# A change to a kernel

A Trainium2 kernel in raw Bass. Each change is traced through the code before it is run; then its result is given, and at the end why.

## The inputs

From the reference program:

~~~python
D_MODEL = 1024
BATCH = 1
SEQ = 256
DEPTH = 1
DN_HEADS = 4
DN_HEAD_DIM = 128
DN_WIDTH = DN_HEADS * DN_HEAD_DIM
DN_CONV = 4
DN_CHUNK = 64
MB_HEADS = 8
MB_HEAD_DIM = 64
MB_WIDTH = MB_HEADS * MB_HEAD_DIM
MB_BLOCK = 256
MB_TOPK = 3
MB_QCHUNK = 32
N_BRANCH = 2
IN_COLS = 4 * DN_WIDTH + 2 * DN_HEADS + 4 * MB_WIDTH + N_BRANCH * D_MODEL
NORM_EPS = 1e-6
LRU_W = 256
LRU_BLOCKS = 4
LRU_BLOCK_W = LRU_W // LRU_BLOCKS
LRU_C = 8.0
CONV_W = 4
MLSTM_HEADS = 4
MLSTM_HEAD_DIM = 64
MLSTM_W = MLSTM_HEADS * MLSTM_HEAD_DIM
MLSTM_CHUNK = 64
SB_HEADS = 4
SB_HEAD_DIM = 64
SB_W = SB_HEADS * SB_HEAD_DIM
SB_BLOCK = 128
FF = ((8 * D_MODEL // 3 + 255) // 256) * 256
EPS = 1e-6
SPLIT_SIZES = (LRU_W, LRU_W, 2 * MLSTM_W, MLSTM_W, MLSTM_W, MLSTM_HEADS, MLSTM_HEADS,
               SB_W, SB_W, SB_W, D_MODEL, D_MODEL, D_MODEL)
IN_COLS_2 = sum(SPLIT_SIZES)
GRID_W = 64
N_MEM = 256
HEAD_DIM = 64
NA_HEADS = 6
NA_WIDTH = NA_HEADS * HEAD_DIM
NA_WIN_ROWS = 8
NA_WIN_COLS = 16
def setup_inputs(seed=0):
    out = dict(first_inputs(seed))
    for name, value in second_inputs(seed + 1).items():
        if name != "x":
            out[name + "_2"] = value
    for name, value in third_inputs(seed + 2).items():
        if name != "x":
            out[name + "_3"] = value
    return out
def setup_inputs(seed=0):
    import zlib
    import numpy as np
    out = dict(_drawn_inputs(seed))
    spreads = {}
    factors = {'g_pre': 3.109,
     'g_post': 3.6,
     'dn_norm_g': 3.835,
     'norm_mix_g_2': 2.998,
     'lru_ba_2': 8.0,
     'lru_bx_2': 8.0,
     'mlstm_ig_b_2': 31.297,
     'norm_mix_g_3': 3.825,
     'norm_mem_g_3': 26.001,
     'na_rpb_3': 35.48,
     'rw_mu_w_3': 33.098,
     'rw_w2_3': 8.598,
     'rw_a0_3': 3.324,
     'rw_k_k_3': 43.4,
     'rw_k_a_3': 4.801,
     'rw_ln_g_3': 45.096,
     'rw_ln_b_3': 43.984,
     'norm_ffn_g_3': 23.167,
     'norm_final_g_3': 8.112,
     'norm_ffn_g_2': 5.696}
    for name, (base, spread) in spreads.items():
        noise = np.random.default_rng([zlib.crc32(name.encode()), seed]).standard_normal(out[name].shape)
        drawn = base * np.exp(spread * noise) if base else spread * noise
        out[name] = jnp.asarray(drawn.astype(out[name].dtype))
    for name, factor in factors.items():
        out[name] = (out[name] * factor).astype(out[name].dtype)
    return out
~~~

## The kernel

This version passes the check below. Parts that the changes do not touch are left out, as marked.

~~~python
from collections import Counter
from contextlib import ExitStack
import concourse.bass as bass
from concourse import mybir
import numpy as np
F32 = mybir.dt.float32
ALU = mybir.AluOpType
ACT = mybir.ActivationFunctionType
AX_X = mybir.AxisListType.X
P = 128
S = 256
TT = S // P
D = 1024
DC = D // P
BANK = 512
TILE = 512
RING = 6
SLOT = DC * TILE
# ... lines 19 to 34 left out
EXP, CAP, EFF = 16, 2 * S // 16, 2 * D
# ... lines 36 to 81 left out
    at, places = 0, {}
# ... lines 83 to 86 left out
PARAM_ROWS = {
# ... lines 88 to 104 left out
class Chip:
    def __init__(self, nc, ctx, ins):
        self.nc, self.ins = nc, ins
# ... lines 108 to 111 left out
        self.ring = sb("ring", RING * SLOT)
# ... lines 113 to 127 left out
        self.ps = ctx.enter_context(nc.psum_tensor("ps", [P, 8, BANK], F32))
# ... lines 129 to 134 left out
        self.w_landed = [sem(f"w_landed{u}") for u in range(RING)]
        self.tile_done = [sem(f"tile_done{u}") for u in range(RING)]
        self.psum_free = [sem(f"psum_free{u}") for u in range(2)]
        self.tiles = [0] * RING
# ... lines 139 to 145 left out
        self.count = {"products": 0, "vectors": 0, "activations": 0, "pools": 0, "loads": 0}
# ... lines 147 to 165 left out
        at = TT * 3840 - (of - n) * DC * S
# ... lines 167 to 170 left out
    def slot(self, slot, width):
        return self.ring[:, slot * SLOT:(slot + 1) * SLOT].rearrange("p (c n) -> p c n", n=width)
    def const(self, name):
        at, n = self.places[name]
        return self.constants[:, at:at + n]
    def col(self, name, n=0):
        group, row, _, _, _ = PARAM_ROWS[name]
# ... lines 178 to 185 left out
        self.k, self.at, self.end = k, first_slot * SLOT, RING * SLOT
# ... lines 187 to 195 left out
def issue(k, sp, loads):
    for slot, before, dst, src in loads:
        sp.wait_ge(k.tile_done[slot], before + 1)
        sp.dma_start(dst, src).then_inc(k.w_landed[slot], 16)
# ... lines 200 to 206 left out
class Stream:
# ... lines 208 to 210 left out
            n = part["tiles"]
# ... lines 212 to 226 left out
    def ahead(self):
# ... lines 228 to 233 left out
def project(k, hT, stream, narrow=None, vector=None, between=None, sync=None, gpsimd=None, ahead=()):
# ... lines 235 to 247 left out
    def _(sp):
# ... lines 249 to 251 left out
        for n, part in enumerate(stream.parts):
            beside(n, "sync", sp)
            def load(i, u, slot):
                dst, src = stream.tile(part, 2 * i + u, slot)
                sp.wait_ge(k.tile_done[slot], i + (part["start"][slot] + 1))
                sp.dma_start(dst, src).then_inc(k.w_landed[slot], 16)
            each_tile(sp, part["tiles"], part["first_slot"], load, skip=part["skip"])
        issue(k, sp, ahead)
    @block.tensor
    def _(pe):
        k.wait_finished(pe, "vector", "scalar", "gpsimd")
        for index, part in enumerate(stream.parts):
            if narrow and index == 1:
                w, out, n, landed = narrow
                pe.wait_ge(k.late_landed, landed)
# ... lines 267 to 274 left out
            def multiply(i, u, slot):
                wt = k.ring[:, slot * SLOT:(slot + 1) * SLOT].rearrange("p (c n) -> p c n", n=TILE)
                pe.wait_ge(k.w_landed[slot], i * 16 + 16 * (part["start"][slot] + 1))
# ... lines 278 to 289 left out
                last.then_inc(k.tile_done[slot], 1)
            each_tile(pe, part["tiles"], part["first_slot"], multiply)
# ... lines 292 to 294 left out
    def _(act):
        k.wait_finished(act, "tensor", "vector", "gpsimd")
        for index, part in enumerate(stream.parts):
# ... lines 298 to 302 left out
            def copy(i, u, slot):
                act.wait_ge(k.tile_done[slot], i + (part["start"][slot] + 2))
# ... lines 305 to 308 left out
            each_tile(act, part["tiles"], part["first_slot"], copy)
# ... lines 310 to 325 left out
    first, n = part["first_slot"], part["tiles"]
    for slot, m in ((first, (n + 1) // 2), (1 - first, n // 2)):
# ... lines 328 to 347 left out
def tok_part(k, w, col, width, tiles, rows, at, func=ACT.Copy):
    return {"w": columns(w, col, width), "width": width, "tiles": tiles, "channel_major": False,
            "out": to_tok(k, rows, at, width), "func": func}
def gate_part(k, w, col, tiles, gate, chunk=0):
# ... lines 352 to 354 left out
class Merge:
# ... lines 356 to 365 left out
        for half in range(2):
# ... lines 367 to 372 left out
        self.before = self.STEPS if earlier else Counter()
# ... lines 374 to 380 left out
    def wait_out(self, k, engine, t, h):
        if (t, h) == (1, 1):
            slot, before = self.out[1]
            engine.wait_ge(k.tile_done[slot], before + 2)
        else:
            engine.wait_ge(self.out_done, self.before["out_done"] + 2 * t + h + 1)
def branch_products(k, pe, m):
    nc = k.nc
    for i, (p, b) in enumerate(m.order):
        br = m.branches[b]
        if p == 0:
            if "landed" in br:
                pe.wait_ge(br["landed"], 16)
            else:
                pe.wait_ge(k.w_landed[br["slot"]], 16 * (br["before"] + 1))
# ... lines 396 to 402 left out
        if m.ends_tile(p, b):
            last.then_inc(k.tile_done[br["slot"]], 1)
        else:
            last.then_inc(m.branch_done, 1)
def merge_branches(k, dve, m):
    nc = k.nc
    done = 0
    for i, (p, b) in enumerate(m.order):
        br = m.branches[b]
        pair = slice(2 * p, 2 * p + 2)
        if m.ends_tile(p, b):
            dve.wait_ge(k.tile_done[br["slot"]], br["before"] + 2)
# ... lines 415 to 419 left out
        if b == 0:
            nc.vector.tensor_tensor(m.mixed[:, pair, :], sums, gate, ALU.mult).then_inc(m.branch_read, 1)
# ... lines 422 to 429 left out
def output_product(k, pe, m, t, h, c):
    if (t, h) == (0, 0) and c % 2 == 0:
        pe.wait_ge(m.merged, m.before["merged"] + c // 2 + 1)
    slot, before = m.out[c // 4]
    if (t, h) == (0, 0) and c % 4 == 0:
        pe.wait_ge(k.w_landed[slot], 16 * (before + 1))
    product = k.nc.tensor.matmul(k.ps[:, 4 + 2 * t + h, :], m.mixed[:, c, t * P:(t + 1) * P], k.slot(slot, D)[:, c % 4, h * BANK:(h + 1) * BANK],
                                 start=c == 0, stop=c == DC - 1)
    if (t, h) == (1, 1) and c % 4 == 3:
        product.then_inc(k.tile_done[slot], 1)
# ... lines 440 to 444 left out
        last = k.nc.tensor.transpose(k.ps[:, 4 + 2 * t + c // 4, c % 4 * P:(c % 4 + 1) * P], m.rows[:, t, c * P:(c + 1) * P], k.const("ident"))
# ... lines 446 to 450 left out
        last = k.nc.scalar.activation(k.hT[:, c, t * P:(t + 1) * P], k.ps[:, 4 + 2 * t, c * P:(c + 1) * P], ACT.Copy, scale=gain(c))
# ... lines 452 to 455 left out
        last = k.nc.vector.tensor_scalar(k.hT[:, c, t * P:(t + 1) * P], k.ps[:, 5 + 2 * t, (c - DC // 2) * P:(c - DC // 2 + 1) * P], gain(c), None, ALU.mult)
# ... lines 457 to 459 left out
        self.sums, self.half, self.root, self.rstd = [k.stat[:, 8 * n:8 * n + 8] for n in range(4)]
# ... lines 461 to 464 left out
def first_merge(k, m, tiles, ahead):
# ... lines 466 to 482 left out
        issue(k, sp, [tile["load"] for tile in tiles])
# ... lines 484 to 486 left out
    def _(pe):
# ... lines 488 to 507 left out
        for tile in tiles:
            pe.wait_ge(k.w_landed[tile["slot"]], 16 * (tile["before"] + 1))
# ... lines 510 to 518 left out
        project_rows(mixed_tile, 2, 1, range(DC)).then_inc(k.tile_done[mixed_tile["slot"]], 1)
        project_rows(narrow_tile, 3, 1, range(DC)).then_inc(k.tile_done[narrow_tile["slot"]], 1)
# ... lines 521 to 543 left out
    def _(act):
# ... lines 545 to 568 left out
        for t in range(TT):
            if t == 0:
                act.wait_ge(first_done, 1)
            else:
                act.wait_ge(k.tile_done[mixed_tile["slot"]], mixed_tile["before"] + 2)
# ... lines 574 to 576 left out
            else:
                act.wait_ge(k.tile_done[narrow_tile["slot"]], narrow_tile["before"] + 2)
# ... lines 579 to 610 left out
class GateFill:
    UNITS = 2
    def __init__(self, k, name, tiles, first_slot=None):
        self.tiles, self.loads = [], []
# ... lines 615 to 623 left out
    def products(self, k, pe):
        for i, (slot, before, gate) in enumerate(self.tiles):
            pe.wait_ge(k.w_landed[slot], 16 * (before + 1))
            w = k.slot(slot, TILE)
            for n in range(TILE // P):
# ... lines 629 to 631 left out
                for c in range(DC):
# ... lines 633 to 636 left out
                    elif c == DC - 1 and n == 3:
                        product.then_inc(k.tile_done[slot], 1)
                    yield
    def copy(self, k, act, unit):
        slot, before, gate = self.tiles[unit // 2]
        if unit % 2 == 0:
            act.wait_ge(self.done, unit // 2 + 1)
        else:
            act.wait_ge(k.tile_done[slot], before + 2)
        pair = slice(unit % 2 * 2, unit % 2 * 2 + 2)
        k.nc.scalar.activation(gate[:, pair, :], k.ps[:, unit % 4, :].rearrange("p (c s) -> p c s", s=S), ACT.Sigmoid).then_inc(self.read, 1)
# ... lines 648 to 656 left out
        before = 4 * (n - 1)
# ... lines 658 to 667 left out
    before = 4 * 5
# ... lines 669 to 684 left out
    def sums(bank, at=0):
        return k.ps[:, bank, at:at + 256].rearrange("p (m n) -> p m n", m=4)
    for n in range(1, 6):
        before = 4 * (n - 1)
# ... lines 689 to 695 left out
    before = 4 * 5
# ... lines 697 to 719 left out
    for half in range(2):
# ... lines 721 to 726 left out
    ins = k.ins
    early, late = [(k.constants[:, 0:EARLY_CONSTANTS], ins["constants"][:, 0:EARLY_CONSTANTS])], []
    for name, (g, row, n, at, m) in PARAM_ROWS.items():
# ... lines 730 to 740 left out
def head(k, x, ahead):
# ... lines 742 to 769 left out
    def _(sp):
        k.wait_finished(sp, "tensor", "vector", "scalar", "gpsimd")
        for u in MOD_ORDER:
            sp.dma_start(k.slot(u, TILE), columns(k.ins["w_ada"], 0, TILE)(u)).then_inc(k.w_landed[u], 16)
        issue(k, sp, ahead)
    @block.tensor
    def _(pe):
        k.wait_finished(pe, "vector", "scalar", "gpsimd")
        for u in range(RING):
            pe.sem_inc(k.tile_done[u], 1)
# ... lines 780 to 796 left out
        for at, u in enumerate(MOD_ORDER):
            pe.wait_ge(k.w_landed[u], 16)
            modulation_products(k, cw, k.slot(u, TILE), u).then_inc(k.tile_done[u], 1)
# ... lines 800 to 808 left out
    def _(act):
        k.wait_finished(act, "tensor", "vector", "gpsimd")
        for u in range(2):
            act.sem_inc(k.psum_free[u], 1)
# ... lines 813 to 817 left out
        group, row, n, _, _ = PARAM_ROWS["c"]
        nc.scalar.activation(cw, along(k.cols[:, group, row:row + n], CAP), ACT.Silu).then_inc(k.activations, 1)
# ... lines 820 to 825 left out
        for u in MOD_ORDER[0::2]:
            act.wait_ge(k.tile_done[u], 2)
            nc.scalar.copy(rows[:, u * TILE:(u + 1) * TILE], k.ps[:, u, :]).then_inc(k.activations, 1)
# ... lines 829 to 834 left out
    def _(dve):
# ... lines 836 to 841 left out
        for half in range(2):
            u = MOD_ORDER[2 * half + 1]
            dve.wait_ge(k.tile_done[u], 2)
            nc.vector.tensor_copy(rows[:, u * TILE:(u + 1) * TILE], k.ps[:, u, :]).then_inc(k.vectors, 1)
            dve.wait_ge(k.products, ROWS_TURNED[half])
            group, row, n, _, _ = PARAM_ROWS["b_ada"]
            k.vchain(nc.vector.tensor_tensor(both(k.mod[:, 0:2 * DC], half), both(k.ps[:, half_bank[half], 0:2 * DC], half),
                                             both(k.cols[:, group, row:row + 2 * DC], half), ALU.add))
            group, row, n, _, _ = PARAM_ROWS["g_pre"]
# ... lines 851 to 875 left out
def delta_inputs(k, s, parts):
# ... lines 877 to 885 left out
    MAGNITUDE, DECAYS, ROWS, REST, DIAG, SHIFTED, NORMALISED, COPIED = [v0 + n for n in range(1, 9)]
    SOFTPLUS, SQUARES, NORMS, SCALES = [a0 + n for n in range(1, 5)]
# ... lines 888 to 894 left out
    post_gate_landed, post_gate_done = [k.sem(f"post_gate_{what}") for what in ("landed", "done")]
# ... lines 896 to 900 left out
    def vector(dve):
# ... lines 902 to 917 left out
        dve.sem_inc(k.vectors, 1)
# ... lines 919 to 1004 left out
    def pairs(pe):
# ... lines 1006 to 1042 left out
    half = MB_H // 2
# ... lines 1044 to 1318 left out
    tiles = second_layer_first_tiles(k)
# ... lines 1320 to 1338 left out
        self.sp = k.xs[:, :, :].rearrange("p t n -> p (t n)")[:, 0:4 * (S + P)].rearrange("p (h n) -> p h n", h=4)
        self.f, self.mag, self.i, self.b, self.rows = [k.stat[:, 8 * n:8 * n + 8] for n in range(5)]
        self.rate, self.lru_mag = k.stat[:, 64:66], k.stat[:, 66:68]
def lru_and_weights(k, s, parts, out):
    nc = k.nc
    r, i, a, th, h = s.lru
    g, row, n, _, _ = PARAM_ROWS["lru_lambda_2"]
# ... lines 1346 to 1349 left out
    SOFTPLUS, GATES, DECAYS, ROOT, GELU = [a0 + n for n in (1, 2, 3, 4, 5)]
# ... lines 1351 to 1399 left out
    def vector(dve):
# ... lines 1401 to 1408 left out
        dve.sem_inc(k.vectors, 1)
# ... lines 1410 to 1418 left out
        dve.sem_inc(k.vectors, 1)
        dve.wait_ge(k.activations, GATES)
# ... lines 1421 to 1435 left out
        row = k.ps[:, 4:6, :].rearrange("p b (m n) -> p (b m) n", m=2)
# ... lines 1437 to 1446 left out
def memory_and_sticks(k, s, fill, out, yT, m):
# ... lines 1448 to 1460 left out
    def pair(g):
# ... lines 1462 to 1466 left out
    passed, exps, sticks_done, y_copied, y_turned = [k.sem(f"sticks_{what}") for what in ("passed", "exps", "done", "y_copied", "y_turned")]
    block = k.next_stage()
    @block.sync
    def _(sp):
        k.wait_finished(sp, "tensor", "vector", "scalar", "gpsimd")
        issue(k, sp, m.loads[2:3])
        sp.dma_start(*m.loads[1][2:]).then_inc(m.branches[1]["landed"], 16)
# ... lines 1474 to 1476 left out
    def _(pe):
# ... lines 1478 to 1557 left out
        pe.wait_ge(y_copied, 2)
# ... lines 1559 to 1561 left out
    def _(dve):
# ... lines 1563 to 1588 left out
        def read_sticks(g):
            dve.wait_ge(z_done, g + 1)
            k.vchain(nc.vector.tensor_scalar(z[:, pair(g)], k.ps[:, 4 + 2 * g:6 + 2 * g, 0:W], SB_D ** -0.5, None, ALU.mult))
            softplus_vector(k, dve, z[:, pair(g)], mag[:, pair(g)]).then_inc(z_read, 1)
        def keep(g):
# ... lines 1594 to 1596 left out
            nc.vector.tensor_tensor(sp_[:, pair(g), S:W], sp_[:, pair(g), S:W], over(k.const("upper_strict"), 2), ALU.mult).then_inc(inside, 1)
        def pass_on(g):
# ... lines 1599 to 1601 left out
            nc.vector.tensor_tensor(z[:, pair(g), S:W], z[:, pair(g), S:W], over(k.const("neg_not_upper_strict"), 2), ALU.add).then_inc(passed, 1)
        def copy_values(g):
            dve.wait_ge(sticks_done, g + 1)
            nc.vector.tensor_copy(y_s[:, :, g * P:(g + 1) * P], k.ps[:, 4 + 2 * g, 0:S].rearrange("p (t n) -> p t n", t=TT)).then_inc(y_copied, 1)
# ... lines 1606 to 1619 left out
    def _(act):
# ... lines 1621 to 1628 left out
        def softplus(g):
            act.wait_ge(z_read, g + 1)
            softplus_scalar(k, mag[:, pair(g)]).then_inc(kept, 1)
        def exponential(g):
            act.wait_ge(passed, g + 1)
            nc.scalar.activation(z[:, pair(g)], z[:, pair(g)], ACT.Exp).then_inc(exps, 1)
# ... lines 1635 to 1661 left out
def second_merge_and_ffn(k, m, dst, stream, early, ahead):
# ... lines 1663 to 1667 left out
    n_tiles, first, start, free = part["tiles"], part["first_slot"], part["start"], part["copied"]
# ... lines 1669 to 1689 left out
    def opening_done(engine, count):
        engine.wait_ge(k.vectors, v0 + count)
# ... lines 1692 to 1700 left out
    def landed(engine, n):
        engine.wait_ge(k.w_landed[slot_of(n)], 16 * (start[slot_of(n)] + n // 2 + 1))
# ... lines 1703 to 1720 left out
    def _(sp):
# ... lines 1722 to 1724 left out
        for n in range(part["skip"], n_tiles):
            slot = slot_of(n)
            dst_n, src = stream.tile(part, n, slot)
            sp.wait_ge(k.tile_done[slot], start[slot] + n // 2 + 1)
            sp.dma_start(dst_n, src).then_inc(k.w_landed[slot], 16)
# ... lines 1730 to 1732 left out
    def _(pe):
# ... lines 1734 to 1771 left out
        for n in range(n_tiles):
# ... lines 1773 to 1794 left out
            multiply(chain_sums(n), sums[:, 2], weights[:, 2], False, freed=k.tile_done[slot_of(n)]).then_inc(k.products, 1)
# ... lines 1796 to 1895 left out
class FfnOut:
    def __init__(self, k):
        self.tiles, self.loads = [], []
        for slot, first, n in ((2, 0, 4), (3, 4, 4), (4, 8, 4), (5, 12, 4), (0, 16, 4), (1, 20, 2)):
# ... lines 1900 to 1908 left out
        self.before = Counter()
        self.rows = k.xn
    def wait_out(self, k, engine, t, h):
        if (t, h) == (1, 1):
            slot, before, _, _ = self.tiles[3]
            engine.wait_ge(k.tile_done[slot], before + 2)
# ... lines 1915 to 1918 left out
def ffn_out(k, f, act_t, first, ahead):
    nc = k.nc
    st = MergeStats(k)
    at = FFC * S + 2 * BANK
# ... lines 1923 to 1936 left out
    def _(pe):
        k.wait_finished(pe, "vector", "scalar", "gpsimd")
        def product(t, h, c, order):
            slot, before, at_c, n = f.tile_of(c)
            if (t, h) == (0, 0) and c == at_c:
                pe.wait_ge(k.w_landed[slot], 16 * (before + 1))
# ... lines 1943 to 1951 left out
        for c in order[0:16]:
# ... lines 1953 to 1955 left out
            if c == at_c + n - 1 and slot in (0, 1, 2, 3):
                last.then_inc(k.tile_done[slot], 1)
# ... lines 1958 to 1960 left out
        for c in order[16:22]:
# ... lines 1962 to 1964 left out
            if c in (11, 15):
                last.then_inc(k.tile_done[f.tile_of(c)[0]], 1)
# ... lines 1967 to 1971 left out
        pe.wait_ge(k.w_landed[first["slot"]], 16 * (first["before"] + 1))
# ... lines 1973 to 1978 left out
        project_rows(1, 1, range(DC)).then_inc(k.tile_done[first["slot"]], 1)
# ... lines 1980 to 2004 left out
    def _(act):
# ... lines 2006 to 2022 left out
        for t in range(TT):
            if t == 0:
                act.wait_ge(first_done, 1)
            else:
                act.wait_ge(k.tile_done[first["slot"]], first["before"] + 2)
# ... lines 2028 to 2050 left out
def second_layer(k, stream):
# ... lines 2052 to 2055 left out
    project(k, k.hT, stream, ahead=fill.loads[0:2], **beside)
    k.advance(**counts)
    names = ("w_out_lru_2", "w_out_mlstm_2", "w_out_sb_2")
    m = Merge(k, "second", [{"rows": lambda c, n=n: k.chan[:, (0, 4, 6)[n] + c, PAD:PAD + S], "w": k.ins[name][0], "chunks": 2,
                             "gate": k.gates(3, n), **({"at": 2 * D, "landed": k.sem("second_b_landed")} if n == 1 else {})} for n, name in enumerate(names)],
# ... lines 2061 to 2067 left out
    first = third_layer_first_tile(k)
# ... lines 2069 to 2071 left out
def load_bias(k, sp, tiles, landed):
# ... lines 2073 to 2075 left out
    for r in range(n_rows):
        at = GRID * (1 - r % 2)
        for i in range(n_rows):
            first = (NA_ROWS - 1 - r + i) * cols + NA_COLS - 1 - (GRID - 1)
            src = bass.AP(tensor=rpb.tensor, offset=rpb.offset + first, ap=[[1, GRID], [rows * cols, NA_H], [1, GRID]])
            sp.dma_start(tiles[r // 2][at:at + GRID, :, i * GRID:(i + 1) * GRID], src).then_inc(landed, 16)
# ... lines 2082 to 2084 left out
        first = 2 * SLOT
# ... lines 2086 to 2088 left out
        at = first + 8 * n6
# ... lines 2090 to 2104 left out
        at = first + 5 * n6
# ... lines 2106 to 2116 left out
        rest.at = first + 7 * n6
# ... lines 2118 to 2120 left out
        self.sq, self.extra = [rest.take(TT * RW_W).rearrange("p (t n) -> p t n", t=TT) for _ in range(2)]
def mem_rows(k):
    return k.xn[:, :, :].rearrange("p t n -> p (t n)").rearrange("p (c s) -> p c s", s=S)
def rwkv_inputs(k, s, shifted_parts):
# ... lines 2125 to 2132 left out
    LATENT, DECAY_RATES, RATES, NORMS, DECAYS = [a0 + n for n in range(1, 6)]
# ... lines 2134 to 2136 left out
    mem_landed, mem_summed, mem_normed, mem_turned, mem_ready = [k.sem(f"mem_{what}") for what in ("landed", "summed", "normed", "turned", "ready")]
# ... lines 2138 to 2165 left out
    def vector(dve):
# ... lines 2167 to 2186 left out
        dve.sem_inc(k.vectors, 1)
# ... lines 2188 to 2207 left out
        dve.sem_inc(k.vectors, 1)
# ... lines 2209 to 2213 left out
        dve.sem_inc(k.vectors, 1)
# ... lines 2215 to 2221 left out
    def latent(act):
# ... lines 2223 to 2225 left out
        act.sem_inc(k.activations, 1)
# ... lines 2227 to 2256 left out
    def decays(act):
# ... lines 2258 to 2264 left out
        act.sem_inc(k.activations, 1)
# ... lines 2266 to 2272 left out
def rwkv(k, s, fill, out):
# ... lines 2274 to 2373 left out
        before = v0 + 2 * GROUPS * 4
# ... lines 2375 to 2393 left out
        before = p0 + 2 * GROUPS * 4
# ... lines 2395 to 2419 left out
    def _(pe):
        k.wait_finished(pe, "vector", "scalar", "gpsimd")
        for m, (half, t, dc) in enumerate(units):
# ... lines 2423 to 2426 left out
        for m, (half, t, dc) in enumerate(units):
# ... lines 2428 to 2439 left out
        for step in range(STEPS):
# ... lines 2441 to 2459 left out
            for m, (half, t_m, dc) in enumerate(units):
# ... lines 2461 to 2468 left out
    def _(dve):
# ... lines 2470 to 2475 left out
        for step in range(STEPS):
            t, tk = step // 2, rows64(step % 2)
            dve.wait_ge(k.products, p0 + 4 + 3 * step)
            for half in range(2):
                m = slice(12 * half + 6 * t, 12 * half + 6 * t + 6)
# ... lines 2481 to 2487 left out
        for half in range(2):
            m = slice(12 * half, 12 * half + 12)
# ... lines 2490 to 2509 left out
def group_norm_and_attentions(k, s, fill, out, branch_loads):
    nc = k.nc
    y, bonus, gain, offset, sq, extra = s.y, s.bonus, s.gain, s.offset, s.sq, s.extra
# ... lines 2513 to 2519 left out
    y_turned, y_copied, gains_landed = k.sem("third_y_turned"), k.sem("third_y_copied"), k.sem("rwkv_gains_landed")
# ... lines 2521 to 2551 left out
    def _(pe):
# ... lines 2553 to 2643 left out
        pe.wait_ge(y_copied, 1)
# ... lines 2645 to 2653 left out
        pe.wait_ge(y_copied, 2)
# ... lines 2655 to 2659 left out
    def _(dve):
# ... lines 2661 to 2682 left out
        def normalise():
# ... lines 2684 to 2691 left out
            k.vchain(nc.vector.tensor_tensor(y_rw, y_rw, extra, ALU.add))
            nc.vector.tensor_tensor(y_rw, y_rw, rows[:, :, RW_W:2 * RW_W], ALU.mult).then_inc(rw_done, 1)
        def copy_y(n, chunk, chunks):
# ... lines 2695 to 2698 left out
            last.then_inc(y_copied, 1)
# ... lines 2700 to 2704 left out
        nc.vector.tensor_copy(extra, k.ps[:, 6:8, 0:RW_W]).then_inc(rows_read, 1)
# ... lines 2706 to 2775 left out
class Annex:
    def __init__(self, k, tiles):
        chan = k.chan[:, :, :].rearrange("p c s -> p (c s)")[:, 0:SLOT]
        self.places = {6: k.constants[:, LASTING_CONSTANTS:LASTING_CONSTANTS + SLOT], 7: chan, 8: k.tok[:, 0:SLOT], 9: k.tok[:, SLOT:2 * SLOT]}
        beyond = k.chan[:, :, :].rearrange("p c s -> p (c s)")[:, SLOT:SLOT + D]
        self.split = {10: [k.x[:, 0, :], k.x[:, 1, :], beyond, k.tok[:, 2 * SLOT:2 * SLOT + D]]}
        self.held = [*self.places, *self.split]
        self.landed = k.sem("annex_landed")
        self.all_landed = 16 * (len(self.places) + 4 * len(self.split))
        self.done = k.sem("annex_done")
        self.tiles = tiles
    def load(self, sp, q):
        sp.dma_start(self.places[q], self.tiles[q](0)).then_inc(self.landed, 16)
# ... lines 2789 to 2803 stand in the diff
    router_gain = k.cols[:, group, row:row + DC]
    aff = k.stat[:, 76:76 + 2 * EXP].rearrange("p (t e) -> p t e", t=TT)
    pos = k.stat[:, 32:32 + 2 * EXP].rearrange("p (t e) -> p t e", t=TT)
    top, total = k.stat[:, 64:66], k.stat[:, 66:68]
    best = k.stat[0:EXP, 112:120]
    LOGITS, AFFINITY, PLACES, CHOSEN_PLACES, JUNK = 4, 6, 7, 5, 2
    QUARTER, LAST_BANKS = BANK // 2, (7, 3)
    n_tiles = len(tiles)
    base = list(k.tiles)
# ... lines 2813 to 2822 stand in the diff
    act_t = hT[:, 2 * TILE:3 * TILE].rearrange("p (i j n) -> p i j n", i=4, j=4)
    y = xn[:, 0:D]
    rows = xn[0:EXP, 0:4 * S].rearrange("p (n s) -> p n s", s=S)
    work, chosen, number, ones = [rows[:, n, :] for n in range(4)]
    xe = xn[:, D:D + DC * CAP].rearrange("p (c n) -> p c n", c=DC)
    hot_first, hot_next = [xn[:, at:at + TT * CAP].rearrange("p (t n) -> p t n", t=TT) for at in (1280, 1344)]
    copies = xn[:, 1408:1408 + TT * P].rearrange("p (t n) -> p t n", t=TT)
    way = xn[:, 1664:1664 + S]
    picked = k.xs[:, :, :].rearrange("p t (c n) -> p t c n", c=DC)
# ... lines 2832 to 2838 stand in the diff
    y_copied = [k.sem("y_copied0"), k.sem("y_copied1")]
    first_half = k.sem("first_half_of_result")
    stored = k.sem("stored")
    p0, v0, a0 = k.starts()
    ROUTER, SHIFTED, SHARED, CHOSEN, NUMBERED, HOT = v0 + 1, v0 + 1, v0 + 1 + TT, v0 + 2 + 2 * TT, v0 + 3 + 2 * TT, v0 + 4 + 2 * TT
    EXPONENTIAL, LOGIT, AFFINITIES, POSITIONS = a0, p0, p0 + TT, p0 + TT + 1
    CHOSEN_COPIED = a0 + TT + 1
    GAIN, SQUARED = 16 * (k.count["loads"] + 1), CHOSEN_COPIED + 1
# ... lines 2847 to 2850 left out
    gain = annex.places[7][:, 0:D]
    rows_entered = k.sem("residual_rows_entered")
    st = MergeStats(k)
    out_rows = out.rearrange("b (t p) d -> t p (b d)", p=P)
    def ways_added(engine, t, h):
# ... lines 2856 to 2864 stand in the diff
            return
        u, turn_of_ring = ring_place(q, opening)
        engine.wait_ge(k.tile_done[u], e * first + (base[u] + 2 + turn_of_ring))
    block = k.next_stage()
    @block.sync
    def _(sp):
        k.wait_finished(sp, "tensor", "vector", "scalar", "gpsimd")
        issue(k, sp, m.loads[3:])
        issue(k, sp, ahead[0:1])
        annex.load(sp, 6)
        issue(k, sp, ahead[1:4])
        annex.load(sp, 7)
        annex.load_row(sp, 10, 2)
        annex.load_row(sp, 10, 3)
        sp.wait_ge(m.merged, m.before["merged"] + DC // 2)
        annex.load(sp, 8)
        annex.load(sp, 9)
        issue(k, sp, ahead[4:])
        sp.wait_ge(m.normed, m.before["normed"] + TT)
# ... lines 2884 to 2899 stand in the diff
                         tiles[last_down](EXP - 1).rearrange("p (i n) -> p i n", n=D)[:, :, half]).then_inc(landed, 16)
        sp.wait_ge(annex.done, annex.held.index(7) + 1)
        sp.dma_start(gain, k.ins["norm_final_g_3"].partition_broadcast(P)).then_inc(k.loads, 16)
        for t in range(TT):
            sp.wait_ge(k.vectors, NORMED + 2 * t + 2)
# ... lines 2905 to 2908 left out
    def _(pe):
        k.wait_finished(pe, "vector", "scalar", "gpsimd")
        def gather(hot, chunks, bank=GATHERED):
            for c in chunks:
                for t in range(TT):
                    last = nc.tensor.matmul(k.ps[:, bank, c * CAP:(c + 1) * CAP], picked[:, t, c, :], hot[:, t, :], start=t == 0, stop=t == TT - 1)
            return last
# ... lines 2916 to 2920 left out
        def logits(t, chunks, turned):
# ... lines 2922 to 2924 left out
            for c in chunks:
                last = nc.tensor.matmul(k.ps[:, LOGITS + t, 0:EXP], k.hT[:, c, t * P:(t + 1) * P], router[:, c, :], start=c == 0, stop=c == DC - 1)
            if chunks[-1] == DC - 1:
                last.then_inc(k.products, 1)
        def last_product(quarter, c):
# ... lines 2930 to 2933 left out
            if quarter and c % 4 == 3:
                product.then_inc(k.tile_done[slot], 1)
            elif c == DC - 1:
# ... lines 2937 to 2971 left out
        for t in range(TT):
            pe.wait_ge(k.vectors, SHARED + t + 1)
            last = nc.tensor.transpose(k.ps[0:EXP, AFFINITY, t * P:(t + 1) * P], aff[:, t, :], k.const("ident"))
# ... lines 2975 to 2977 left out
        for bank, src, ready in ((CHOSEN_PLACES, chosen, CHOSEN), (PLACES, number, NUMBERED)):
            pe.wait_ge(k.vectors, ready)
            for t in range(TT):
                last = nc.tensor.transpose(k.ps[:, bank, t * EXP:(t + 1) * EXP], src[:, t * P:(t + 1) * P], k.const("ident")[0:EXP, 0:EXP])
            last.then_inc(k.products, 1)
        pe.wait_ge(k.vectors, HOT)
        gather(hot_first, (0,), GATHERED).then_inc(gathered, 1)
        gather(hot_first, (1,), GATHERED - 1).then_inc(gathered, 1)
        for sem in (silu, hidden, turned, *y_copied):
            pe.sem_inc(sem, 1)
        def turn_way(e):
            pe.wait_ge(copies_ready, e + 1)
            for t in range(TT):
                last = nc.tensor.transpose(k.ps[:, GATE, t * P:(t + 1) * P], copies[:, t, :], k.const("ident"))
            last.then_inc(way_turned, 1)
        def slot(q, width, opening):
            if opening and q in annex.places:
                return annex.places[q].rearrange("p (c n) -> p c n", n=width)
            assert not (opening and q in annex.split)
            u = ring_place(q, opening)[0]
            return k.ring[:, u * SLOT:(u + 1) * SLOT].rearrange("p (c n) -> p c n", n=width)
        def down_row(q, i, opening):
            if opening and q in annex.split:
                return annex.split[q][i]
            return slot(q, D, opening)[:, i, :]
        def landed(e, q, opening):
# ... lines 3004 to 3011 stand in the diff
            else:
                product.then_inc(k.tile_done[ring_place(q, opening)[0]], 1)
        def idle_products(bank):
            for _ in range(2):
                nc.tensor.matmul(k.ps[:, bank, :], k.const("ident"), k.xs[:, 0, 0:BANK], start=True, stop=True)
# ... lines 3017 to 3019 left out
        def down_products(e, j, h, opening):
            for i in range(4):
                last = nc.tensor.matmul(k.ps[32 * i:32 * i + 32, Y + h, :], act_t[:, i, j, :],
                                        down_row(2 * GATES + j, i, opening)[:, h * BANK:(h + 1) * BANK], start=j == 0, stop=j == NJ - 1)
            if (j, h) == (NJ - 1, 0):
                last.then_inc(first_half, 1)
            return last
        def last_tile_and_ways(e):
            j = NJ - 1
            landed(e, last_down, False)
            down_products(e, j, 0, False)
            pe.wait_ge(way_ready, e + 1)
            pe.wait_ge(y_copied[0], e + 2)
            ways(e, 0, 0)
            pe.wait_ge(last_half_landed, 16)
            release(down_products(e, j, 1, False), last_down, False)
            ways(e, 0, 1)
# ... lines 3037 to 3073 stand in the diff
            for i in range(4):
                last = nc.tensor.transpose(k.ps[:, TURNED, i * P:(i + 1) * P], hidden_rows[:, i::4], k.const("ident"))
            last.then_inc(turned, 1)
            turn_way(e)
            pe.wait_ge(act_ready, e + 1)
            pe.wait_ge(y_copied[1], e + 1)
            for j in range(NJ - 1 if closing else NJ):
                q = 2 * GATES + j
                landed(e, q, opening)
                for h in range(2):
                    if j == 0 and h == 1 and not closing and not opening:
                        pe.wait_ge(xe_ready, e + GATES + 2)
                    last = down_products(e, j, h, opening)
                release(last, q, opening)
                if closing:
                    idle_products(UP)
                if opening:
                    if j == 0:
                        pe.wait_ge(hot_ready, 1)
                    last = gather(hot_next, (2 * j, 2 * j + 1), UP)
                    if j == NJ - 1:
                        last.then_inc(gathered, 1)
            if closing:
# ... lines 3097 to 3099 left out
            for h in range(2):
                pe.wait_ge(y_copied[h], e + 2)
                for t in range(TT):
                    ways(e, h, t)
        expert(0, opening=True)
        with pe.Fori(1, EXP - 1) as e:
            expert(e)
        expert(EXP - 1, closing=True)
        k.finish(pe, "tensor")
    @block.scalar
# ... lines 3110 to 3116 stand in the diff
            act.wait_ge(turned, e + 2)
            nc.scalar.copy(act_t.rearrange("p i j n -> p (i j n)"), k.ps[:, TURNED, :]).then_inc(act_ready, 1)
        def result(e, opening=False):
            act.wait_ge(first_half, e + 1)
            nc.scalar.copy(y[:, 0:BANK], k.ps[:, Y, :]).then_inc(y_copied[0], 1)
# ... lines 3122 to 3128 left out
        nc.scalar.copy(pos, k.ps[:, CHOSEN_PLACES, 0:2 * EXP].rearrange("p (t e) -> p t e", t=TT)).then_inc(k.activations, 1)
# ... lines 3130 to 3132 left out
        with act.Fori(1, EXP) as e:
# ... lines 3134 to 3137 left out
        for h in range(2):
            for t in range(TT):
                ways_added(act, t, h)
                square = nc.scalar.activation(k.ps[:, GATE, :], k.ps[:, 2 * t + h, :], ACT.Square, accum_out=st.sums[:, 2 * t + h:2 * t + h + 1])
# ... lines 3142 to 3153 left out
    def _(dve):
        k.wait_finished(dve, "tensor", "scalar", "gpsimd")
        def tokens(n, chunks=slice(0, DC), bank=GATHERED):
            dve.wait_ge(gathered, n + 1)
            rows = k.ps[:, bank, 0:DC * CAP].rearrange("p (c n) -> p c n", c=DC)
            nc.vector.tensor_tensor(xe[:, chunks, :], rows[:, chunks, :], along(k.row_gain[:, chunks], CAP), ALU.mult).then_inc(xe_ready, 1)
        def way_back(e):
            dve.wait_ge(way_turned, e + 1)
            nc.vector.tensor_copy(way, k.ps[:, GATE, 0:S]).then_inc(way_ready, 1)
        def up(e, opening=False):
            dve.wait_ge(silu, e + 2)
            dve.wait_ge(turned, e + 1)
            tile_is_done(dve, e, last_up, opening)
            nc.vector.tensor_tensor(hidden_rows, gated, k.ps[:, UP, :], ALU.mult).then_inc(hidden, 1)
        def result(e, opening=False):
            tile_is_done(dve, e, last_down, opening)
            nc.vector.tensor_copy(y[:, BANK:D], k.ps[:, Y + 1, :]).then_inc(y_copied[1], 1)
# ... lines 3171 to 3173 left out
        def add_quarter(quarter):
            if quarter:
                slot, prior = m.out[1]
                dve.wait_ge(k.tile_done[slot], prior + 2)
# ... lines 3178 to 3185 left out
        def shift(t):
            sums = k.ps[:, LOGITS + t, 0:EXP]
# ... lines 3188 to 3197 left out
        def hot(e, dst, sem):
            if not isinstance(e, int) or e > 1:
                dve.wait_ge(copies_ready, e)
            return nc.vector.tensor_tensor(dst, over(k.const("slot_number"), TT), pos[:, :, bass.ds(e, 1)].broadcast_to([P, TT, CAP]), ALU.is_equal).then_inc(sem, 1)
        def four_copies(e, src):
            for t in range(TT):
                last = nc.vector.tensor_tensor(copies[:, t, :].rearrange("p (i n) -> p i n", i=4), over(src[:, t, :], 4),
                                               aff[:, t, bass.ds(e, 1)].unsqueeze(2).broadcast_to([P, 4, CAP]), ALU.mult)
            last.then_inc(copies_ready, 1)
        nc.vector.tensor_tensor(router, router, along(router_gain, EXP), ALU.mult).then_inc(k.vectors, 1)
# ... lines 3208 to 3225 left out
        for n in range(CAP // 8):
            src = k.ps[0:EXP, AFFINITY, 0:S] if n == 0 else work
# ... lines 3228 to 3234 left out
        k.vchain(nc.vector.tensor_tensor(pos, pos, k.ps[:, PLACES, 0:2 * EXP].rearrange("p (t e) -> p t e", t=TT), ALU.mult))
        hot(0, hot_first, k.vectors)
        hot(1, hot_next, hot_ready)
        tokens(0, slice(0, 1))
        tokens(1, slice(1, 2), GATHERED - 1)
        dve.wait_ge(hot_ready, 1)
        four_copies(0, hot_first)
        tokens(2, slice(2, 4))
        tokens(3, slice(4, 6), GATHERED - 1)
        tokens(4, slice(6, 8))
        up(0, True)
        way_back(0)
        four_copies(1, hot_next)
        tokens(GATES + 1, bank=UP)
        hot(2, hot_next, hot_ready)
        result(0, True)
        with dve.Fori(1, EXP - 2) as e:
            up(e)
            tokens(e + GATES + 1)
            way_back(e)
            four_copies(e + 1, hot_next)
            hot(e + 2, hot_next, hot_ready)
            result(e)
        up(EXP - 2)
        tokens(EXP - 2 + GATES + 1)
        way_back(EXP - 2)
        four_copies(EXP - 1, hot_next)
        result(EXP - 2)
        up(EXP - 1)
        way_back(EXP - 1)
        result(EXP - 1)
# ... lines 3266 to 3275 left out
    for u in range(RING):
        k.tiles[u] += first * EXP
def third_layer_first_tile(k):
    slot, width = 2, NA_H * HD
    before = k.claim(slot)
    w = k.ins["w_in_3"][0, :, 2 * width:3 * width].rearrange("(c p) n -> p c n", p=P)
    return {"slot": slot, "before": before, "width": width, "load": (slot, before, k.slot(slot, TILE)[:, :, 0:width], w)}
def third_layer_stream(k):
# ... lines 3284 to 3290 left out
    return Stream(k, [
# ... lines 3292 to 3294 left out
        *[gate_part(k, w, 2816 + n * TILE, 1, k.gates(3, n // 2), n % 2 * 4) for n in range(2)],
# ... lines 3296 to 3300 left out
def third_layer(k, stream, out):
# ... lines 3302 to 3306 left out
    fill = GateFill(k, "third_gates", [(w[0, :, 2816 + n * TILE:2816 + (n + 1) * TILE], k.gates(3, n // 2)[:, n % 2 * 4:n % 2 * 4 + 4, :]) for n in range(2, 6)],
                    first_slot=0)
    rwkv(k, s, fill, k.xn)
    m = Merge(k, "third", [
        {"rows": lambda c: k.chan[:, c, PAD:PAD + S], "w": k.ins["w_branch_na_3"][0], "chunks": 3, "gate": k.gates(3, 0)},
        {"rows": lambda c: k.chan[:, 6 + c, PAD:PAD + S], "w": k.ins["w_branch_rw_3"][0], "chunks": 3, "gate": k.gates(3, 1)},
# ... lines 3313 to 3322 stand in the diff
        with nc.Block() as block:
            k.block = block
            second = first_layer(k, x)
            third = second_layer(k, second)
            third_layer(k, third, out)
# ... lines 3328 to 3339 left out
~~~

## The check

Each version is built for the chip and then run in the instruction-level simulator with its race detector on. The run must end, and the outputs must be finite and agree with the reference within bounds. A version can fail by a data race, a semaphore race, a deadlock, NaN or inf, wrong values, a read of memory that it has not written, or a refusal by the build. The simulator fills memory that was never written with NaN and refuses most reads of bytes that still belong to an earlier tile.

## Change 1, to the kernel above

~~~diff
--- before.py
+++ after.py
@@ -2789,15 +2789,19 @@
     def load_row(self, sp, q, i):
         sp.dma_start(self.split[q][i], self.tiles[q](0)[:, i * D:(i + 1) * D]).then_inc(self.landed, 16)
 def expert_tiles(k):
-    def rows_in(name, n):
-        return lambda e: k.ins[name][0, bass.ds(e, 1), :, :].rearrange("a (p c) n -> p (a c n)", p=P)[:, n * SLOT:(n + 1) * SLOT]
-    def rows_down(j):
-        return lambda e: k.ins["w_exp_down_3"][0, bass.ds(e, 1), j * TILE:(j + 1) * TILE, :].rearrange("a (p i) n -> p (a i n)", p=P)
-    tiles = []
+    def rows_in(name, n, count=1):
+        return lambda e: k.ins[name][0, bass.ds(e, 1), :, :].rearrange("a (p c) n -> p (a c n)", p=P)[:, n * SLOT:(n + count) * SLOT]
+    def rows_down(j, count=1):
+        pair = slice(j // 2 * 2 * TILE, (j // 2 + 1) * 2 * TILE)
+        return lambda e: k.ins["w_exp_down_3"][0, bass.ds(e, 1), pair, :].rearrange("a (p i) n -> p (a i n)", p=P)[:, j % 2 * SLOT:(j % 2 + count) * SLOT]
+    tiles, pairs = [], []
     for n in range(DC // 2):
         tiles += [rows_in("w_exp_gate_3", n), rows_in("w_exp_up_3", n)]
-    return tiles + [rows_down(j) for j in range(EFF // TILE)]
-def third_merge_and_experts(k, m, ahead, tiles, annex, out):
+        if n % 2 == 0:
+            pairs += [rows_in("w_exp_gate_3", n, 2), rows_in("w_exp_up_3", n, 2)]
+    tiles += [rows_down(j) for j in range(EFF // TILE)]
+    return tiles, pairs + [rows_down(j, 2) for j in range(0, EFF // TILE, 2)]
+def third_merge_and_experts(k, m, ahead, tiles, pairs, annex, out):
     nc = k.nc
     router = k.narrow_w[:, 128:256].rearrange("p (c n) -> p c n", n=EXP)
     group, row = PARAM_ROWS["norm_ffn_g_3"][0:2]
@@ -2813,10 +2817,19 @@
     first = n_tiles // RING
     extra = len(annex.held)
     refills = k.sem("refills")
-    def load(sp, e, q, u, before):
-        sp.wait_ge(k.tile_done[u], before)
-        sp.sem_inc(refills, 1)
+    def wait_released(sp, e, at):
+        u = ring_slot(at)
+        sp.wait_ge(k.tile_done[u], e * first + (base[u] + 1 + at // RING))
+    def load(sp, e, q, at, by):
+        wait_released(sp, by, at)
+        u = ring_slot(at)
         sp.dma_start(k.ring[:, u * SLOT:(u + 1) * SLOT], tiles[q](e)).then_inc(k.w_landed[u], 16)
+    def load_pair(sp, e, q, at, by):
+        for n in range(2):
+            wait_released(sp, by, at + n)
+            sp.sem_inc(refills, 1)
+        u = ring_slot(at)
+        sp.dma_start(k.ring[:, u * SLOT:(u + 2) * SLOT], pairs[q // 2](e)).then_inc(k.w_landed[u], 16)
     hT = k.hT[:, :, :].rearrange("p c s -> p (c s)")
     xn = k.xn[:, :, :].rearrange("p t n -> p (t n)")
     gated, hidden_rows = hT[:, 0:TILE], hT[:, TILE:2 * TILE]
@@ -2832,7 +2845,7 @@
     GATE, UP, TURNED, Y = 4, 5, 6, 6
     GATHERED = Y + 1
     GATES, NJ = DC // 2, EFF // TILE
-    last_gate, last_up, last_down = 2 * GATES - 2, 2 * GATES - 1, n_tiles - 1
+    last_gate, last_up, last_down = {True: 2 * GATES - 2, False: 2 * GATES - 3}, 2 * GATES - 1, n_tiles - 1
     xe_ready = k.sem("expert_tokens_ready")
     way_ready, way_used = k.sem("way_back_ready"), k.sem("way_back_used")
     silu, hidden, turned, act_ready = k.sem("silu"), k.sem("hidden"), k.sem("turned"), k.sem("act_ready")
@@ -2856,9 +2869,11 @@
         engine.wait_ge(way_used, 2 * TT * (EXP - 1) + TT * h + t + 1)
     gathered, hot_ready = k.sem("tokens_gathered"), k.sem("tokens_hot_ready")
     copies_ready, way_turned = k.sem("ways_copies_ready"), k.sem("ways_turned")
+    def ring_slot(at):
+        return (at + 1) % RING
     def ring_place(q, opening):
         at = q if opening and q < RING else q - extra
-        return at % RING, at // RING
+        return ring_slot(at), at // RING
     def tile_is_done(engine, e, q, opening=False):
         if opening and q in annex.held:
             engine.wait_ge(annex.done, annex.held.index(q) + 1)
@@ -2884,16 +2899,16 @@
         for t in range(TT):
             sp.wait_ge(rows_entered, t + 1)
             annex.load_row(sp, 10, t)
-        with sp.Fori(0, EXP - 1) as e:
-            for at in range(RING, n_tiles + RING):
-                u, q = at % RING, at + extra
-                load(sp, e if q < n_tiles else e + 1, q % n_tiles, u, e * first + (base[u] + 1 + at // RING))
-        for at in range(RING, n_tiles - extra - 1):
-            u = at % RING
-            load(sp, EXP - 1, at + extra, u, (EXP - 1) * first + base[u] + 1 + at // RING)
-        at = n_tiles - extra - 1
-        u = at % RING
-        sp.wait_ge(k.tile_done[u], (EXP - 1) * first + base[u] + 1 + at // RING)
+        load(sp, 0, last_down, n_tiles - extra - 1, 0)
+        with sp.Fori(0, EXP - 2) as e:
+            for q in range(0, n_tiles, 2):
+                load_pair(sp, e + 1, q, n_tiles - extra + q, e)
+        for q in range(0, n_tiles - 2, 2):
+            load_pair(sp, EXP - 1, q, n_tiles - extra + q, EXP - 2)
+        at = n_tiles - extra + last_down
+        load(sp, EXP - 1, last_down - 1, at - 1, EXP - 2)
+        wait_released(sp, EXP - 2, at)
+        u = ring_slot(at)
         for h, landed in enumerate((k.w_landed[u], last_half_landed)):
             half = slice(h * BANK, (h + 1) * BANK)
             sp.dma_start(k.ring[:, u * SLOT:(u + 1) * SLOT].rearrange("p (i n) -> p i n", n=D)[:, :, half],
@@ -3004,8 +3019,15 @@
             if opening and q in annex.held:
                 pe.wait_ge(annex.landed, annex.all_landed)
                 return
+            if in_pair(e, q, opening):
+                q -= q % 2
             u, turn_of_ring = ring_place(q, opening)
+            if q == last_down and not opening:
+                pe.wait_ge(k.w_landed[u], 16 * (base[u] + 3))
+                return
             pe.wait_ge(k.w_landed[u], e * (16 * first) + 16 * (base[u] + 1 + turn_of_ring))
+        def in_pair(e, q, opening):
+            return not opening and not (isinstance(e, int) and e == EXP - 1 and q >= last_down - 1)
         def release(product, q, opening):
             if opening and q in annex.held:
                 product.then_inc(annex.done, 1)
@@ -3037,37 +3059,40 @@
             pe.wait_ge(y_copied[1], e + 2)
             for t in range(TT):
                 ways(e, 1, t)
+        def hidden_block(j, bank):
+            return k.ps[32 * j:32 * j + 32, bank, :].rearrange("n (p i) -> n p i", i=4)
+        def hidden_columns(row, j):
+            return row.rearrange("p (pair r half i) -> p pair half r i", pair=NJ // 2, half=2, i=4)[:, j // 2, j % 2, :, :]
         def expert(e, opening=False, closing=False):
-            for n in range(GATES):
-                if opening and n:
+            for q in range(2 * GATES):
+                g, n = (q % 2, q // 2) if opening else (q // 2 % 2, q // 4 * 2 + q % 2)
+                bank = (GATE, UP)[g]
+                if opening and n and g == 0:
                     pe.wait_ge(xe_ready, n + 2)
-                elif n == 0 and not opening:
+                elif q == 0 and not opening:
                     pe.wait_ge(xe_ready, e + (GATES + 1))
-                for g, bank in enumerate((GATE, UP)):
-                    q = 2 * n + g
-                    if n == 0:
-                        pe.wait_ge((silu, hidden)[g], e + 1)
-                    landed(e, q, opening)
-                    for cc in range(2):
-                        if opening and q == 0:
-                            pe.wait_ge(xe_ready, cc + 1)
-                        for j in range(NJ):
-                            last = nc.tensor.matmul(k.ps[32 * j:32 * j + 32, bank, :], xe[:, 2 * n + cc, :],
-                                                    slot(q, EFF, opening)[:, cc, j * TILE:(j + 1) * TILE],
-                                                    start=n == 0 and cc == 0, stop=n == GATES - 1 and cc == 1)
-                    release(last, q, opening)
-                    if closing and n >= GATES // 2:
-                        if q == GATES:
-                            pe.wait_ge(y_copied[1], e + 1)
-                        idle_products(GATHERED)
-                    if opening and g == 0 and n < GATES - 1:
-                        gather(hot_first, (2 * n + 2, 2 * n + 3), GATHERED - n % 2).then_inc(gathered, 1)
-                if not opening and not closing:
-                    if n == 0:
+                if n == 0:
+                    pe.wait_ge((silu, hidden)[g], e + 1)
+                landed(e, q, opening)
+                for cc in range(2):
+                    if opening and q == 0:
+                        pe.wait_ge(xe_ready, cc + 1)
+                    for j in range(NJ):
+                        last = nc.tensor.matmul(hidden_block(j, bank), xe[:, 2 * n + cc, :], hidden_columns(slot(q, EFF, opening)[:, cc, :], j),
+                                                start=n == 0 and cc == 0, stop=n == GATES - 1 and cc == 1)
+                release(last, q, opening)
+                if closing and q >= GATES:
+                    if q == GATES:
+                        pe.wait_ge(y_copied[1], e + 1)
+                    idle_products(GATHERED)
+                if opening and g == 0 and n < GATES - 1:
+                    gather(hot_first, (2 * n + 2, 2 * n + 3), GATHERED - n % 2).then_inc(gathered, 1)
+                if q % 2 and not opening and not closing:
+                    if q == 1:
                         pe.wait_ge(hot_ready, e + 1)
                         pe.wait_ge(y_copied[1], e + 1)
-                    last = gather(hot_next, (2 * n, 2 * n + 1))
-                    if n == GATES - 1:
+                    last = gather(hot_next, (q - 1, q))
+                    if q == 2 * GATES - 1:
                         last.then_inc(gathered, 1)
             pe.wait_ge(hidden, e + 2)
             pe.wait_ge(y_copied[0], e + 1)
@@ -3110,7 +3135,7 @@
     def _(act):
         k.wait_finished(act, "tensor", "vector", "gpsimd")
         def gate(e, opening=False):
-            tile_is_done(act, e, last_gate, opening)
+            tile_is_done(act, e, last_gate[opening], opening)
             act.wait_ge(hidden, e + 1)
             nc.scalar.activation(gated, k.ps[:, GATE, :], ACT.Silu).then_inc(silu, 1)
         def down(e):
@@ -3313,10 +3338,10 @@
         {"rows": lambda c: k.chan[:, 3 + c, PAD:PAD + S], "w": k.ins["w_branch_mem_3"][0], "chunks": 2, "gate": k.gates(3, 2)},
     ], k.ins["w_out_3"][0], slots=(2, 0, 3, 1, 4), earlier=k.merge)
     group_norm_and_attentions(k, s, fill, k.xn, m.loads)
-    tiles = expert_tiles(k)
+    tiles, pairs = expert_tiles(k)
     annex = Annex(k, tiles)
-    ahead = [(u, k.tiles[u], k.slot(u, TILE).rearrange("p c n -> p (c n)"), tiles[u](0)) for u in (5, 2, 0, 3, 1, 4)]
-    third_merge_and_experts(k, m, ahead, tiles, annex, out)
+    ahead = [(u, k.tiles[u], k.slot(u, TILE).rearrange("p c n -> p (c n)"), tiles[(u - 1) % RING](0)) for u in (5, 2, 0, 3, 1, 4)]
+    third_merge_and_experts(k, m, ahead, tiles, pairs, annex, out)
 def program(nc, x, ins, out):
     with ExitStack() as ctx:
         k = Chip(nc, ctx, ins)
~~~

### Trace

1. Hunks in order.
- `expert_tiles`: `rows_in` and `rows_down` gain `count`. The down rows now come from a 1024-row pair. A list `pairs` is returned beside `tiles`.
- Loads: `wait_released`, `load` and `load_pair` touch `ring`, `tile_done`, `w_landed` and `refills`.
- `last_gate` becomes a dict keyed by opening.
- `ring_slot(at) = (at + 1) % RING` replaces `at % RING`.
- The SP refill loop is rewritten in pairs, with singles at both ends.
- `landed` gains `in_pair` and a special case for `last_down`.
- `expert`: flat loop over q, new gate/up order, strided `hidden_columns`, 3-D PSUM view of banks GATE 4 and UP 5.
- Scalar `gate` indexes the dict; `ahead` loads `tiles[(u - 1) % RING]`.

2. Constants: D=1024, DC=8, GATES=4, EFF=2048, TILE=512, NJ=4, so `n_tiles` is 12, `first` is 2 and SLOT is 4096. EXP=16 and CAP=32. The annex holds q=6..10, so `extra` is 5 and `last_down` is 11. A tile of expert e beyond the annex has global place G = 12e+q-5, slot (G+1)%6, turn G//6. Opening tiles q=0..5 have G=q, and opening q=11 has G=6.

3. Do the first six loads land where the PE looks? `ahead` slots 5,2,0,3,1,4 receive tiles 4,1,5,2,0,3, and `ring_slot(q)` gives slots 1,2,3,4,5,0 for q=0..5. They agree. The order of slots, with their `k.tiles[u]` guards, is unchanged. Slots 1 and 4 still load last, after the output product has released them, and nothing ahead of them on SP depends on tile 0. This closes.

4. Pair placement: `load_pair(sp, e + 1, q, n_tiles - extra + q, e)` has at=7+q. For q=0,2,4,6,8,10 the first slots are 2,4,0,2,4,0. Each is even, so `(u + 2) * SLOT` is at most 6*SLOT: in bounds and adjacent. `pairs[q // 2]` is gate 0-1, up 0-1, gate 2-3, up 2-3, down 0-1, down 2-3. A gate pair slices n*4096 to (n+2)*4096 of 16384. A down pair takes 0 to 8192 of 8 rows of 1024. The destination is also 8192 wide.

5. Release waits: a load at G must follow G-6. `e * first + (base[u] + 1 + at // RING)` is base+1+turn, and `tile_done` starts at 1 and rises once per tile.
- First trip: at 7 and 8 wait for base+2 on slots 2 and 3, met by opening q=1 and q=2.
- q=4: at 11 and 12 wait for base+2 on slot 0 (opening q=5) and base+3 on slot 1 (opening q=0, then q=11).
- Middle, e=7, q=6: at 13, 14 give 14+base+3 on slots 2 and 3. These are G=97 and 98, turn 16, so base+17 is needed and asked for.
- Last: by=14, at=17 on slot 0 asks for base+31. The occupant G=179 has turn 29, giving base+31. At 18 on slot 1 asks for base+32; G=180, turn 30, gives base+32.

6. Could the loads deadlock by holding one half for the other? Pair G=2k+1, 2k+2 waits only for G=2k-5 and 2k-4, earlier in the PE's consumption order. G=11,12 needs opening q=11, whose own load (G=6, slot 1) is issued before the loop. Expert 1 starts with G=7..10, already loadable by then. No cycle.

7. Landing counts: do odd slots, which now get no increments from the pair loads, break `landed`? In a pair `q -= q % 2` moves the wait to the even slot. Expert 1, q=0: at=-5, turn -1, so 32+16*base = 16*(base+2). Slot 2 received G=1 and G=7, which matches. Expert 1, q=11 becomes q=10: slot 0, turn 0, 16*(base+3); slot 0 received G=5, 11 and 17. Opening q=11 waits on slot 1 for 16*(base+2), after G=0 and the single load G=6.

8. Closing expert, e=15: q=8 and 9 use pair G=183 at slot 4. q=10 is single on slot 0, waiting for 480+16*(base+1) = 16*(base+31), exact for turn 30. q=11 waits for `16 * (base[u] + 3)` on slot 1: that semaphore counted G=0, G=6 and now the first half, so three. The second half uses `last_half_landed`, as before. In the PE loop `e` is not an int, so `in_pair` is true throughout; in the opening it is false.

9. Can two DMAs in flight share a landing semaphore, against the DMA page's warning in the Trainium skill? A new load into slot u waits for `tile_done` of its slots, which the PE raises only after waiting for the full previous landing. In a pair both tiles are released by products behind the even slot's wait. Odd bytes are therefore ordered too, and slot 1's G=6 load is covered before G=11,12 by base+3.

10. Weight meaning: the down row for (j,p,i) is (j//2)*1024+p*8+(j%2)*4+i, from `"a (p i) n -> p (a i n)"` with i of 8 and offset j%2*SLOT. `hidden_columns` splits 2048 as pair 2, r 128, half 2, i 4, so [j//2, j%2, r, i] is column (j//2)*1024+r*8+(j%2)*4+i. `hidden_block` stores it at r*4+i. The transpose of `hidden_rows[:, i::4]` then puts row r under i, and `down_row(...)` i multiplies the same feature. Annex 8, 9 and row-split 10, and single tiles 10 and 11, use the same `rows_down`.

11. Legality: the moving operand is [128 partitions, 128 step 8, 4 step 1], 512 elements; the output is 512 contiguous fp32 in one bank, partitions 32j..32j+31. Partitions come from dim 0 alone. The strided read is on SBUF and stays in its 2048-element row.

12. Accumulation order: opening keeps gate/up alternation. Otherwise q=0..7 maps to gate n0,n1, up n0,n1, gate n2,n3, up n2,n3. Start falls on q=0 and q=2, stop on q=5 and q=7. GATE and UP are different banks and the four j are different quadrants, so no `first_mm` clears another sum. The `silu` wait falls before q=0 and `hidden` before q=2, the first writes of each bank.

13. Does scalar read GATE too early? `last_gate[False]` is 5: at=0, slot 1, wait 2e+base+2, which G=12e (turn 2e) supplies. Opening gives 6, held, `annex.done` at 1. `last_up` 7 is at=2, slot 3; `last_down` is slot 1, turn 1. Both remain the last tile of their group. While scalar reads GATE the PE writes UP, another bank.

14. Gathers: odd q=1,3,5,7 take chunks (0,1),(2,3),(4,5),(6,7); the q=1 wait on `hot_ready` and `y_copied[1]` and the increment at q=7 are retained. DVE rewrites `xe` only after `gathered`, which comes after the last xe product at q=7. Closing idle products still begin at q=4 behind `y_copied[1]`.

15. `refills` is incremented only in pairs now; no printed line waits on it. Lines 3097-3099 are left out, but the diff leaves them alone. Expert coverage: loop e=0..13 loads 1..14, and the tail loads 15.

16. No fault was found. The riskiest access is the read of an odd ring slot without its own landing signal, closed by `q -= q % 2` with the even slot's exact count; next is the feature permutation, closed by step 10. The forecast is a pass.

Verdict before the run: it passes the check (chance of passing: 90 in 100).

### Result

The version passed the check. It also gave the right result on a Trainium2 chip.

## Why change 1 passed

A near version deadlocked:

~~~text
DeadlockException: Deadlock detected!
simulate(): machine quiescent with 23 timeline(s) still parked — deadlock:
  The program has branches, so an instruction said to be still to come may never run.
  Core 0: PE is stuck at I-7649 (Matmult, kernel.py:3041): w_landed1 (Sem104) is 496 and must be >= 960. Everything found on this core that adds to it has run; SP I-6976 (DMACopy, kernel.py:2914) is the last in program order.
  Core 0: ACT is stuck at I-7723 (TensorCopy, kernel.py:3143): first_half_of_result (Sem248) is 15 and must be >= 16. PE I-7652 (Matmult, kernel.py:3041) would add 1, but comes 3 instructions after I-7649, where PE is stuck.
[cut]
~~~

From that version to this one:

~~~diff
--- before.py
+++ after.py
@@ -2826,8 +2826,8 @@
         sp.dma_start(k.ring[:, u * SLOT:(u + 1) * SLOT], tiles[q](e)).then_inc(k.w_landed[u], 16)
     def load_pair(sp, e, q, at, by):
-        wait_released(sp, by, at)
-        wait_released(sp, by, at + 1)
+        for n in range(2):
+            wait_released(sp, by, at + n)
+            sp.sem_inc(refills, 1)
         u = ring_slot(at)
-        sp.sem_inc(refills, 1)
         sp.dma_start(k.ring[:, u * SLOT:(u + 2) * SLOT], pairs[q // 2](e)).then_inc(k.w_landed[u], 16)
     hT = k.hT[:, :, :].rearrange("p c s -> p (c s)")
@@ -3023,4 +3023,7 @@
                 q -= q % 2
             u, turn_of_ring = ring_place(q, opening)
+            if q == last_down and not opening:
+                pe.wait_ge(k.w_landed[u], 16 * (base[u] + 3))
+                return
             pe.wait_ge(k.w_landed[u], e * (16 * first) + 16 * (base[u] + 1 + turn_of_ring))
         def in_pair(e, q, opening):
~~~

Pair loads signal only the slot of their first tile, so the landing count of slot 1, which a pair load only ever fills as its second half, stops following the turns of the ring. The easiest place to break is the closing expert's last tile, which is loaded alone into slot 1.

The general wait `e * (16 * first) + 16 * (base[u] + 1 + turn_of_ring)` with e=15 and turn 1 asks for 16*(base+32). The message's 960 is 16*60, so base is 28. Beyond the loads already counted in base, slot 1 gets three signalling loads: the `ahead` tile, the opening's `load(sp, 0, last_down, ...)`, and the first half of the last tile. That makes 16*31 = 496, exactly the value at which PE I-7649 is parked, with everything that adds already run. ACT I-7723 waits only on a later increment from the stuck PE.

The added `if q == last_down and not opening:` asks for `16 * (base[u] + 3)`, or 496. For earlier experts `q -= q % 2` moves the wait to the even slot first. The rule comes from the code and the message: a wait must count the loads that signal that slot.

The `refills` hunk does not account for this deadlock; no printed line waits on `refills`.

The trace in hindsight. Steps 7 and 8 decided it: step 7 moves a paired tile's wait to the even slot, and step 8 counts three landings on slot 1. The message confirms that count independently: 496 = 16*(28+3), against 960 = 16*(28+32). The result settles, for the simulator and for the one chip run, the doubts over odd slots without a signal of their own, the feature permutation of step 10 and the strided operand of step 11.

Step 3's claim that slots 1 and 4 are released by the output product rests partly on left-out lines of `Merge`; the diff does not touch them.

To carry over. When ring tiles are merged into one load that signals a single slot, recount for every slot how many loads still signal it, and check each wait formula against that count, above all for tiles still loaded alone at the ends.
